# Two-layer transformer forward: feed-forward, pooling mixer, dilated windowed attention with caches

A Trainium2 kernel in raw Bass, and a series of changes to it. Each change is traced through the code, then its result is given.

SP streams weight units into two `raw` buffers; ACT rounds each to `whi`, DVE forms the remainder `wlo`, and PE multiplies both parts with split activations into PSUM pairs such as `pa` and `pb`. DVE adds residuals, Pool accumulates sums and squares for the layer norms, and ACT and DVE together normalise `x`. Attention scores sit in the two banks of `pa`, turned probabilities in `pb`, and values in `pc`, while cached keys and values are loaded by SP for the sample rows. Each engine runs its own instruction stream, and named semaphores with counted waits, offset by `FIRST` and `RES.index`, order every handover. At the end PE transposes `x` into `ps[j % 2]`, ACT and DVE each copy one half of a row into `ytok`, and SP stores it.

## The inputs

The reference program's inputs, by name, type and shape:

~~~text
x_prompt: float32 [1, 512, 1024]
x_sample: float32 [8, 4, 1024]
state_pool: float32 [1, 8, 15, 1024]
cache_kv_w128: float32 [8, 128, 2, 8, 64]
cache_kv_w512: float32 [8, 512, 2, 8, 64]
cache_kv_w2048: float32 [8, 2048, 2, 8, 64]
ln_g: float32 [2, 3, 1024]
ln_b: float32 [2, 3, 1024]
ffn_w13: float32 [2, 2, 1024, 5632]
ffn_w2: float32 [2, 2, 2816, 1024]
pool_w_in: float32 [1, 1024, 1024]
pool_w_grp: float32 [1, 4, 256, 256]
pool_scale: float32 [1, 1024]
pool_w_out: float32 [1, 1024, 1024]
attn_w_kv: float32 [1024, 3072]
attn_w_q: float32 [1, 1024, 1536]
attn_w_o: float32 [1, 512, 1024]
rel_bias: float32 [32, 24]
~~~

## The kernel

This version passes the check below. Parts that the changes do not touch are left out, as marked.

~~~python
import math
from contextlib import ExitStack
import concourse.bass as bass
import numpy as np
from concourse import mybir
F32 = mybir.dt.float32
F32R = mybir.dt.float32r
ACT = mybir.ActivationFunctionType
ALU = mybir.AluOpType
AX_X = mybir.AxisListType.X
P = 128
D, SEQ, DEC_B, DEC_S = 1024, 512, 8, 4
SAMP = DEC_B * DEC_S
T = SEQ + SAMP
HALF = T // 2
DC = D // P
FF = 2816
FC = FF // P
KH = FC // 2
PAD = 15
DH = 64
HEADS = 8
GW = HEADS * DH
GC = GW // P
NG = 3
DIL = (1, 4, 16)
WIN = (128, 512, 2048)
NKEY = 129
NBUCKET, MAXDIST = 32, 2048
QB = SEQ // P
ALPHA = (2.0 * 2) ** 0.25
LN_EPS = 1e-5 / ALPHA ** 2
NEG = -1e30
RP = 384
SK = 390
PG, PB, PS = 0, 48, 96
NPAR = 104
STAGES = [("up0", 22, 8), ("down0", 8, 11), ("pin", 4, 8), ("pgrp", 4, 2), ("pout", 4, 8),
          ("up1", 22, 8), ("down1", 8, 11), ("up2", 22, 8), ("down2", 8, 11),
          ("q", 6, 8), ("kv", 12, 8), ("wo", 4, 4), ("up3", 22, 8), ("down3", 8, 11)]
RES = ("down0", "pout", "down1", "down2", "wo", "down3")
UNITS = {n: u for n, u, _ in STAGES}
KT = {n: k for n, _, k in STAGES}
FIRST, AFTER = {}, {}
# ... lines 45 to 49 left out
def t5_bucket(dist):
    exact = NBUCKET // 2
    if dist < exact:
        return dist
    return min(exact + int(math.log(dist / exact) / math.log(MAXDIST / exact) * (NBUCKET - exact)), NBUCKET - 1)
# ... lines 55 to 72 left out
    for g in (1, 2):
        for r in range(P):
            samp[t5_bucket((P - r) * DIL[g]), 3 + g, g * P + r] = 1.0
        samp[t5_bucket(0), 3 + g, 3 * P + DEC_S + g - 1] = 1.0
    inv = np.zeros((4, 16), np.float32)
    for g in range(4):
        for t in range(16):
            inv[g, t] = 1.0 / min(t + 1, 2 ** (g + 1))
    return {"c_table": table, "c_samp": samp, "c_inv": inv.reshape(1, 64), "c_ident": np.eye(P, dtype=np.float32)}
class Steps:
    def __init__(self, sem):
        self.sem, self.n, self.i, self.start = sem, 0, None, 0
    def add(self, instruction, k=1):
        instruction.then_inc(self.sem, k)
        self.n += k
    def value(self):
        if self.i is None:
            return self.n
        return self.start + self.per * self.i + (self.n - self.start)
    def turn(self, i, per):
        self.i, self.per, self.start = i, per, self.n
    def turns(self, count):
        assert self.n - self.start == self.per, (self.n - self.start, self.per)
        self.n, self.i = self.start + count * self.per, None
def build(nc, A, O):
    ctx = ExitStack()
    names = [0]
    def sb(where, name, shape, dt=F32):
        return where.enter_context(nc.sbuf_tensor("t_" + name, shape, dt))
    def sem(name):
        return ctx.enter_context(nc.semaphore(name))
    with ctx:
# ... lines 105 to 204 left out
        ps = [ctx.enter_context(nc.psum_tensor(f"pair{j}", [P, 2, 512], F32)) for j in range(4)]
        pa, pb, pc, pd = ps
        def halves(t):
            return t[:, :, 0:HALF]
        def split(t):
            return t.rearrange("p (a n) -> p a n", a=2)
        kt_d = nc.dram_tensor("scratch_kt", [NG * GC, P, SEQ], F32)
        kv0_d = nc.dram_tensor("scratch_kv0", [SEQ, 2 * GW], F32)
        xs_d = nc.dram_tensor("scratch_x_parts", [2, P, DC * T], F32)
        tab_d = nc.dram_tensor("scratch_bias_rows", [NG, HEADS, P, RP], F32)
        sb_d = nc.dram_tensor("scratch_samp_bias", [P, SK], F32)
        q_d = nc.dram_tensor("scratch_q", [SAMP, NG * GW], F32)
        sn_d = nc.dram_tensor("scratch_s_new", [SAMP, HEADS * 6], F32)
        pn_d = nc.dram_tensor("scratch_p_new", [2 * P, 6], F32)
# ... lines 219 to 295 left out
        smax_ok = sem("smax_ok")
        sexp_ok = sem("sexp_ok")
        snorm_ok = sem("snorm_ok")
        pkey_t = sem("pkey_t")
        pkey_ok = sem("pkey_ok")
        pnew_out = sem("pnew_out")
        pnew_in = sem("pnew_in")
        onew_ok = sem("onew_ok")
        onew_t = sem("onew_t")
        vcache_in = [sem(f"vcache_in{s}") for s in range(2)]
        sv_done = sem("sv_done")
        ots_ok = sem("ots_ok")
        kt_in = sem("kt_in")
        v_in = sem("v_in")
        b12_in = sem("b12_in")
        b0_pad = sem("b0_pad")
        qk_ok = sem("qk_ok")
        s_done = sem("s_done")
        s_ok = sem("s_ok")
        p_ok = sem("p_ok")
        pt_done = sem("pt_done")
        pt_ok = sem("pt_ok")
        pv_done = sem("pv_done")
        on_ok = sem("on_ok")
        on_t = sem("on_t")
        ot_ok = sem("ot_ok")
        o_ready = sem("o_ready")
        ohi_ok = sem("ohi_ok")
        y_t = sem("y_t")
        y_ok = [sem(f"y_ok{s}") for s in range(2)]
        y_out = sem("y_out")
        b0_in = [sem(f"b0_in{h}") for h in range(2)]
        done = sem("outputs_done")
        DONE = [0]
        def rows(w):
            return w.rearrange("(k p) n -> p k n", p=P)
        w13 = [rows(A["ffn_w13"][f // 2, f % 2]) for f in range(4)]
        w2 = [rows(A["ffn_w2"][f // 2, f % 2]) for f in range(4)]
        w_pin, w_pout = rows(A["pool_w_in"][0]), rows(A["pool_w_out"][0])
# ... lines 335 to 347 left out
        def _(sp):
            def load(dst, src, s, k=16):
                sp.dma_start(dst, src).then_inc(s, k)
# ... lines 351 to 363 left out
            def stream(stage, i):
                for s in range(2):
                    if not (stage == "up0" and isinstance(i, int) and i == 0):
                        sp.wait_ge(lo_made[s], FIRST[stage] + i)
                    sp.dma_start(raw[s][:, 0:KT[stage], :], unit_source(stage, s, i)).then_inc(raw_in[s], 16)
            def stream_all(stage, start=0):
                with sp.Fori(start, UNITS[stage]) as i:
                    stream(stage, i)
# ... lines 372 to 374 left out
            for g in range(NG):
                sp.dma_start(tab_d.ap()[g], tab[:, g, :].unsqueeze(1).to_broadcast([HEADS, P, RP])).then_inc(tab_out, 16)
            sp.wait_ge(sb_evac, 1)
            sp.dma_start(sb_d.ap(), sb_w[:]).then_inc(sb_out, 16)
            for stage in ("down0", "pin", "pgrp", "pout", "up1", "down1"):
                stream_all(stage)
# ... lines 381 to 383 left out
            for n, part in enumerate((xhi, xlo)):
                sp.dma_start(xs_d.ap()[n], part[:].rearrange("p c t -> p (c t)").bitcast(F32)).then_inc(xs_out, 16)
            stream_all("up2", 2)
            stream_all("down2")
            stream("q", 0)
            sp.wait_ge(res_made, DC * RES.index("down2") + DC)
            sp.wait_ge(xs_out, 32)
            for n, part in enumerate((yhi, ylo)):
                sp.dma_start(part[:].rearrange("p c t -> p (c t)").bitcast(F32), xs_d.ap()[n]).then_inc(xs_in, 16)
            stream_all("q", 1)
            def kt_store(i, s):
                g, j = i // 4, i % 4
                if j < 2:
                    sp.wait_ge(kv_evac[s], i + 1)
                    sp.dma_start(kt_d.ap()[g * GC + 2 * j + s], kvt[s][:, 0:SEQ]).then_inc(kt_out[s], 16)
            def kv_store(i, s):
                g, col = i // 4, ((i % 4) * 2 + s) * P
                sp.wait_ge(kv_tok[s], 2 * i + 2)
                if g == 0:
                    sp.dma_start(kv0_d.ap().rearrange("(j p) n -> p j n", p=P)[:, :, col:col + P],
                                 kvp[s][:]).then_inc(kv_out[s], 16)
                    sp.dma_start(O["kv_p0"].rearrange("b w k h d -> (b w) (k h d)")[:, col:col + P],
                                 kvp[s][:, QB - 1, :]).then_inc(kv_out[s], 16)
                else:
                    view = O[f"kv_p{g}"].rearrange("b (j p) k h d -> p (b j) (k h d)", p=P)
                    for h in range(2):
                        sp.dma_start(view[:, 2 * h:2 * h + 2, col:col + P],
                                     kvp[s][:, 2 * h:2 * h + 2, :]).then_inc(kv_out[s], 16)
                sp.dma_start(O[f"kv_s{g}"].rearrange("b t k h d -> (b t) (k h d)")[:, col:col + P],
                             kvs[s][:]).then_inc(kv_out[s], 16)
# ... lines 414 to 416 left out
            def q_cast(b, g):
                return q_d.ap()[DEC_S * b:DEC_S * (b + 1), g * GW:(g + 1) * GW].partition_broadcast(P)
            def sample_keys(b):
                if b >= 1:
                    sp.wait_ge(mul0, b)
                    sp.wait_ge(red0, b)
                load(kc0[:], c0[b, :, 0, :], c0_in)
                load(q_b0[:], q_cast(b, 0), c0_in)
                if b >= 1:
                    sp.wait_ge(mul1, b)
                if b >= 2:
                    sp.wait_ge(red1, b - 1)
                load(kc1[:], c1[b, :, :, 0, :], c1_in)
                load(q_b1[b % 2][:], q_cast(b, 1), c1_in)
                if b >= 1:
                    sp.wait_ge(mul2, b)
                if b >= 2:
                    sp.wait_ge(red2, b - 1)
                load(kc2[:], c2[b, :, 0:DEC_S, 0, :], c2_in)
                load(q_b2[b % 2][:], q_cast(b, 2), c2_in)
            for i in range(UNITS["kv"]):
                stream("kv", i)
                if i == 0:
                    sp.wait_ge(qtok_ok, NG)
                    sp.dma_start(q_d.ap(), q_tok).then_inc(q_out, 16)
                if i == 1:
                    sp.wait_ge(q_out, 16)
                if i >= 1:
                    kt_store(i - 1, 0)
                    if i >= 2:
                        kv_store(i - 2, 1)
                    kt_store(i - 1, 1)
                    kv_store(i - 1, 0)
                    if 2 <= i < DEC_B + 2:
                        sample_keys(i - 2)
            stream("wo", 0)
            kv_store(UNITS["kv"] - 2, 1)
            kv_store(UNITS["kv"] - 1, 0)
            kv_store(UNITS["kv"] - 1, 1)
            sp.wait_ge(mul0, DEC_B)
            sp.wait_ge(red0, DEC_B)
            sp.wait_ge(red1, DEC_B)
            sp.wait_ge(red2, DEC_B)
            for s in range(2):
                sp.wait_ge(kv_out[s], 48 * UNITS["kv"])
# ... lines 462 to 464 left out
            for k, (dst, into) in enumerate(((k_new, knew_in), (v_new, vnew_in))):
                for j in range(DEC_S):
                    for b in range(DEC_B):
                        load(dst[DEC_S * b:DEC_S * (b + 1), j, :], new[0][b, j, k, :].partition_broadcast(DEC_S), into)
                for g in (1, 2):
                    load(dst[:, DEC_S + g - 1, :], new[g].rearrange("b t k n -> (b t) k n")[:, k, :], into)
            def sample_values(b):
                if b >= 2:
                    sp.wait_ge(sv_done, b - 1)
                load(vc0[b % 2][:], c0[b, :, 1, :], vcache_in[b % 2])
                load(vc1[b % 2][:], c1[b, :, :, 1, :], vcache_in[b % 2])
                load(vc2[b % 2][:], c2[b, :, 0:DEC_S, 1, :], vcache_in[b % 2])
            sample_values(0)
            sample_values(1)
            sp.wait_ge(snew_ok, 1)
            sp.dma_start(sn_d.ap(), s_new[:].rearrange("p h j -> p (h j)")).then_inc(snew_out, 16)
            sp.wait_ge(snew_out, 16)
            load(s_nr[:],
                 bass.AP(tensor=sn_d, offset=0, ap=[[6, P], [6 * P, 2], [1, 6]]), snr_in)
            sp.wait_ge(snorm_ok, 1)
            sp.dma_start(bass.AP(tensor=pn_d, offset=0, ap=[[6, P], [6 * P, 2], [1, 6]]),
                         p_row[:, :, NG * P:SK]).then_inc(pnew_out, 16)
            sp.wait_ge(pnew_out, 16)
            load(p_new[:].rearrange("p h j -> p (h j)"),
                 bass.AP(tensor=pn_d, offset=0, ap=[[HEADS * 6, SAMP], [1, HEADS * 6]]), pnew_in)
            for b in range(2, DEC_B):
                sample_values(b)
# ... lines 492 to 497 left out
            for g in (1, 2):
                load(b12[:, :, (g - 1) * P:g * P],
                     bass.AP(tensor=tab_d, offset=g * HEADS * P * RP + P - 1, ap=[[RP - 1, P], [P * RP, HEADS], [1, P]]),
                     b12_in)
            def bias0(r, h, first=False):
                if not first:
                    sp.wait_ge(s_ok, HEADS * (r - 1) + 4 * h + 4)
                for c in range(QB):
                    k0 = P if c == 0 else 0
                    sp.dma_start(b0[32 * c:32 * c + 32, 4 * h:4 * h + 4, k0:256],
                                 bass.AP(tensor=tab_d, offset=4 * h * P * RP + P - 1 - r + k0,
                                         ap=[[RP - 4, 32], [P * RP, 4], [1, 256 - k0]])).then_inc(b0_in[h], 16)
            sp.wait_ge(b0_pad, 1)
            bias0(0, 0, True)
# ... lines 512 to 514 left out
                load(v_p[g][:], O[f"kv_p{g}"].rearrange("b (p r) k h d -> p (b r) k (h d)", r=QB)[:, :, 1, :], v_in)
            for r in range(1, QB):
                bias0(r, 0)
                bias0(r, 1)
            stream_all("wo", 1)
            stream_all("up3")
            stream_all("down3")
            out_p = O["y_p"].rearrange("b (j p) d -> p (b j) d", p=P)
            for j in range(QB):
                sp.wait_ge(y_ok[0], j + 1)
                sp.wait_ge(y_ok[1], j + 1)
                sp.dma_start(out_p[:, j, :], ytok[:, j, :]).then_inc(y_out, 16)
            sp.wait_ge(y_ok[0], QB + 1)
            sp.wait_ge(y_ok[1], QB + 1)
            sp.dma_start(O["y_s"].rearrange("b t d -> (b t) d"), ytok[0:SAMP, QB, :]).then_inc(y_out, 16)
            sp.wait_ge(y_out, 16 * (QB + 1))
            sp.dma_start(O["pool_s"][0, :, 0:PAD - DEC_S, :], A["state_pool"][0, :, DEC_S:PAD, :]).then_inc(done, 16)
            sp.wait_ge(done, 16)
            sp.wait_ge(utok_out, 32)
            for s in range(2):
                sp.wait_ge(kv_out[s], 48 * UNITS["kv"])
                sp.wait_ge(kt_out[s], 16 * UNITS["kv"] // 2)
        @block.tensor
        def _(pe):
            def products(out, s, kt, hi, lo, first=True, last=True, each=None):
                for k in range(kt):
                    if each:
# ... lines 542 to 548 left out
            def stream_x(k):
                return xhi[:, k, :]
            def stream_xl(k):
                return xlo[:, k, :]
            def chunk_wait(count):
                def each(k):
                    pe.wait_ge(x_ready, count - DC + k + 1)
                return each
# ... lines 557 to 567 left out
            def up(stage, ready):
                f, base = int(stage[2]), FIRST[stage]
                def turn(i, each=None):
                    pe.wait_ge(lo_made[0], base + i + 1)
                    if each is None:
                        pe.wait_ge(gate_silu, FC * f + i)
                    products(pa, 0, DC, stream_x, stream_xl, each=each).then_inc(w_used[0], 1)
                    pe.wait_ge(lo_made[1], base + i + 1)
                    if each is None:
                        pe.wait_ge(h_made, FC * f + i)
                    products(pb, 1, DC, stream_x, stream_xl).then_inc(w_used[1], 1)
# ... lines 579 to 581 left out
            def down(stage):
                f, base = int(stage[4]), FIRST[stage]
                def chunk(i, out, first=False):
                    for s in range(2):
                        pe.wait_ge(lo_made[s], base + i + 1)
                        if first:
                            pe.wait_ge(h_lo_made, FC * f + (KH if s == 0 else FC))
                        elif s == 0:
                            pe.wait_ge(res_made, DC * RES.index(stage) + i - 1)
                        products(out, s, KH, lambda k: hhi[:, KH * s + k, :], lambda k: hlo[:, KH * s + k, :],
                                 first=s == 0, last=s == 1).then_inc(w_used[s], 1)
                chunk(0, pa, True)
                chunk(1, pb, True)
                with pe.Fori(2, DC, 2) as i:
                    chunk(i, pa)
                    chunk(i + 1, pb)
            def linear(stage, hi, lo, evac, ready=None, each=None):
                base = FIRST[stage]
                def turn(i, first):
                    for s in range(2):
                        pe.wait_ge(lo_made[s], base + i + 1)
                        if not first:
                            evac(s, i)
                        products(ps[s], s, KT[stage], hi, lo,
                                 each=chunk_wait(ready) if first and s == 0 and ready else None).then_inc(w_used[s], 1)
# ... lines 607 to 667 left out
            linear("q", stream_x, stream_xl, lambda s, i: pe.wait_ge(q_evac, 2 * i - 1 + s), ready)
            pe.wait_ge(q_evac, NG * GC)
            for c in range(NG * GC):
                out = (pc[:, 0, :], pc[:, 1, :], pd[:, 0, :])[c // GC]
                m = nc.tensor.transpose(out[0:SAMP, (c % GC) * P:(c % GC + 1) * P], qt[:, c, SEQ:T], ident[:])
            m.then_inc(q_tr, 1)
            def kv_units(s, i, first=False):
                pe.wait_ge(lo_made[s], FIRST["kv"] + i + 1)
                if not first:
                    pe.wait_ge(kv_evac[s], i)
                products(ps[s], s, DC, lambda k: yhi[:, k, :], lambda k: ylo[:, k, :]).then_inc(w_used[s], 1)
            def kv_transposes(s, i, first=False):
                pe.wait_ge(kv_evac[s], i + 1)
                if not first:
                    pe.wait_ge(kv_tok[s], 2 * i)
                for j in range(QB):
                    nc.tensor.transpose(ps[2 + s][:, 0, j * P:(j + 1) * P], kvt[s][:, j * P:(j + 1) * P], ident[:])
                nc.tensor.transpose(ps[2 + s][0:SAMP, 1, 0:P], kvt[s][:, SEQ:T], ident[:]).then_inc(kv_t[s], 1)
            pe.wait_ge(xs_in, 32)
            kv_units(0, 0, True)
            kv_units(1, 0, True)
            pe.wait_ge(qtok_ok, NG)
            kv_transposes(0, 0, True)
            kv_units(0, 1)
# ... lines 692 to 699 left out
            kv_transposes(1, UNITS["kv"] - 1)
            pe.wait_ge(red0, DEC_B)
            pe.wait_ge(red1, DEC_B)
            pe.wait_ge(red2, DEC_B)
            pe.wait_ge(kv_evac[1], UNITS["kv"])
            for k in range(2):
# ... lines 706 to 708 left out
            pe.wait_ge(snorm_ok, 1)
            for g in range(NG):
                for k in range(2):
                    at = (g % 2) * 256 + k * P
                    m = nc.tensor.transpose(pb[:, g // 2, at:at + P], p_row[:, k, g * P:(g + 1) * P], ident[:])
            m.then_inc(pkey_t, 1)
            pe.wait_ge(pkey_ok, 2)
            pe.wait_ge(kv_tok[0], 2 * UNITS["kv"])
            pe.wait_ge(kv_tok[1], 2 * UNITS["kv"])
            def sample_outputs(b, n, v):
                pe.wait_ge(vcache_in[v], 48 * n + 48)
                for c in range(GC):
                    rhs = p_key[:, 0, bass.ds(32 * b, 32)].rearrange("p (i h) -> p i h", h=HEADS)[:, :, 2 * c:2 * c + 2]
                    nc.tensor.matmul(pc[:, 0, bass.ds(64 * c + 8 * b, 8)], vc0[v][:, c * P:(c + 1) * P], rhs,
                                     start=True, stop=True)
                    for g, vc in ((1, vc1[v]), (2, vc2[v])):
                        for i in range(DEC_S):
                            m = nc.tensor.matmul(pd[:, g - 1, bass.ds(64 * c + 8 * b + 2 * i, 2)],
                                                 vc[:, i, c * P:(c + 1) * P],
                                                 p_key[:, g, bass.ds(32 * b + 8 * i + 2 * c, 2)], start=True, stop=True)
                m.then_inc(sv_done, 1)
            with pe.Fori(0, DEC_B // 2) as n:
                sample_outputs(2 * n, n, 0)
                sample_outputs(2 * n + 1, n, 1)
            pe.wait_ge(onew_ok, 1)
            for c in range(GC):
                m = nc.tensor.transpose(pc[:, 1, 32 * c:32 * c + SAMP], o_new[:, c * P:(c + 1) * P],
                                        ident[0:SAMP, 0:SAMP])
            m.then_inc(onew_t, 1)
            def scores(r, h, first):
                c, lo = h // 2, DH * (h % 2)
                out = pa[:, h % 2, :]
                hd = slice(lo, lo + DH)
                if h >= 2 or not first:
                    pe.wait_ge(s_ok, HEADS * r + h - 1)
                for g in (1, 2):
                    nc.tensor.matmul(out[:, (g + 1) * P:(g + 2) * P], q_r[hd, g * GC + c, :],
                                     k_r[hd, (g - 1) * GC + c, :], start=True, stop=True)
                for b in range(QB):
                    q = q_r[hd, c, 32 * b:32 * b + 32]
                    rows_ = slice(32 * b, 32 * b + 32)
                    if b == 0:
                        for half in range(2):
                            nc.tensor.matmul(out[rows_, half * P:(half + 1) * P], q, kt0[hd, c, 0:P],
                                             start=True, stop=True)
                    else:
                        m = nc.tensor.matmul(out[rows_, 0:256], q, kt0[hd, c, (b - 1) * P:(b + 1) * P],
                                             start=True, stop=True)
                m.then_inc(s_done, 1)
            def turn_probs(r, h, first):
                pe.wait_ge(p_ok, HEADS * r + h + 1)
                if not (first and h < 2):
                    pe.wait_ge(pt_ok, HEADS * r + h - 1)
                for k in range(4):
                    m = nc.tensor.transpose(pb[:, h % 2, k * P:(k + 1) * P], p_p[h % 2][:, k * P:(k + 1) * P], ident[:])
                m.then_inc(pt_done, 1)
            def values(r, h, first):
                pe.wait_ge(pt_ok, HEADS * r + h + 1)
                if h == 0 and not first:
                    pe.wait_ge(on_ok, r)
                out = pc[:, 0, h * DH:(h + 1) * DH]
                pt, cols = pt_p[h % 2], slice(h * DH, (h + 1) * DH)
                for g in (1, 2):
                    nc.tensor.matmul(out, pt[:, (g + 1) * P:(g + 2) * P], v_p[g][:, r, cols], start=g == 1, stop=False,
                                     skip_group_check=True)
                for b in range(QB):
                    rows_ = slice(32 * b, 32 * b + 32)
                    if b:
                        nc.tensor.matmul(out[rows_, :], pt[:, rows_], v_p[0][:, b - 1, cols],
                                         start=False, stop=False, skip_group_check=True)
                    m = nc.tensor.matmul(out[rows_, :], pt[:, P + 32 * b:P + 32 * b + 32], v_p[0][:, b, cols],
                                         start=False, stop=b == QB - 1, skip_group_check=True)
                m.then_inc(pv_done, 1)
            def tile(r, first):
                pe.wait_ge(qk_ok, GC * (r + 1))
                scores(r, 0, first)
                scores(r, 1, first)
                for h in range(HEADS):
                    turn_probs(r, h, first)
                    if h + 2 < HEADS:
                        scores(r, h + 2, first)
                    if first and h == 0:
                        pe.wait_ge(v_in, 16 * NG)
                    values(r, h, first)
                pe.wait_ge(on_ok, r + 1)
                if not first:
                    pe.wait_ge(ot_ok, r)
                for c in range(GC):
                    m = nc.tensor.transpose(pc[:, 1, c * P:(c + 1) * P], o_n[:, c * P:(c + 1) * P], ident[:])
                m.then_inc(on_t, 1)
# ... lines 799 to 804 left out
            linear("wo", lambda k: ohi[:, k, :], lambda k: olo[:, k, :],
                   lambda s, i: pe.wait_ge(res_made, DC * RES.index("wo") + 2 * i - 1 + s))
            norm("wo")
            ready += DC
            up("up3", ready)
            down("down3")
            norm("down3")
            pe.wait_ge(ln_x, DC * RES.index("down3") + DC)
            for j in range(QB + 1):
                if j >= 2:
                    pe.wait_ge(y_ok[0], j - 1)
                    pe.wait_ge(y_ok[1], j - 1)
                n, t0 = (P, j * P) if j < QB else (SAMP, SEQ)
                for c in range(DC):
                    m = nc.tensor.transpose(ps[j % 2][0:n, c // 4, (c % 4) * P:(c % 4 + 1) * P], x[:, c, t0:t0 + n],
                                            ident[:])
                m.then_inc(y_t, 1)
        @block.scalar
        def _(act):
            step = Steps(act_step)
            def round_hi(stage, s, i):
                if stage is None:
                    return
                u = FIRST[stage] + i
                act.wait_ge(raw_in[s], 16 * (u + 1))
                if not (stage == "up0" and isinstance(i, int) and i == 0):
                    act.wait_ge(w_used[s], u)
                nc.scalar.activation(whi[s][:, 0:KT[stage], :], raw[s][:, 0:KT[stage], :], ACT.Copy) \
                    .then_inc(hi_made[s], 1)
            def turns(n, stage, body, unroll=1):
                with act.Fori(0, n - 1) as i:
                    body(i, stage, i + 1)
                body(n - 1, AFTER[stage], 0)
            round_hi("up0", 0, 0)
            round_hi("up0", 1, 0)
            act.wait_ge(par_t, 1)
            nc.scalar.activation(par[:], pc[:, 0, 0:NPAR], ACT.Copy).then_inc(par_ok, 1)
            for c in range(DC):
                act.wait_ge(in_t, c + 1)
                nc.scalar.activation(x[:, c, 0:SEQ], ps[c % 2][:, 0, :], ACT.Copy)
                step.add(nc.scalar.activation(x[:, c, SEQ:T], ps[c % 2][:, 1, 0:SAMP], ACT.Copy))
                act.wait_ge(act_step, step.value())
                nc.scalar.activation(xhi[:, c, :], x[:, c, :], ACT.Copy).then_inc(in_evac, 1)
            act.wait_ge(tab_mm, 1)
            for g, src in enumerate((pa[:, 0, :], pa[:, 1, :], pb[:, 0, :])):
                nc.scalar.activation(tab[:, g, :], src[0:HEADS, 0:RP], ACT.Copy).then_inc(tab_evac, 1)
            act.wait_ge(sb_mm, 1)
            nc.scalar.activation(sb_w[:], pc[:, 0, 0:SK], ACT.Copy).then_inc(sb_evac, 1)
            act.wait_ge(st_t, 1)
            nc.scalar.activation(hist[:].rearrange("p (a c) n -> p a (c n)", a=2), pd[:, :, 0:4 * DEC_B * PAD],
                                 ACT.Copy).then_inc(st_evac, 1)
            def up(stage):
                f, base = int(stage[2]), FIRST[stage]
                def turn(i, nxt, j):
                    act.wait_ge(w_used[0], base + i + 1)
                    act.wait_ge(h_made, FC * f + i)
                    nc.scalar.activation(split(sg[:]), halves(pa), ACT.Silu).then_inc(gate_silu, 1)
                    round_hi(nxt, 0, j)
                    round_hi(nxt, 1, j)
                    act.wait_ge(h_made, FC * f + i + 1)
                    nc.scalar.activation(hhi[:, i, :], hf[:], ACT.Copy).then_inc(h_hi_made, 1)
                turns(FC, stage, turn)
            def square(stage, c, i):
                act.wait_ge(res_made, DC * RES.index(stage) + i + 1)
                act.wait_ge(acc_made, 2 * DC * RES.index(stage) + 2 * i)
                nc.scalar.activation(sq[:], x[:, c, :], ACT.Square).then_inc(sq_made, 1)
            def down(stage):
                def turn(i, nxt, j):
                    round_hi(nxt, 0, j)
                    round_hi(nxt, 1, j)
                    square(stage, i, i)
                turns(DC, stage, turn)
            def norm(stage, k):
                act.wait_ge(stats, 2 * RES.index(stage) + 1)
                nc.scalar.activation(split(mean[:]), halves(pc), ACT.Copy)
                nc.scalar.activation(split(var[:]), halves(pc), ACT.Square).then_inc(ln_mean, 1)
                act.wait_ge(ln_var, 1 * RES.index(stage) + 1)
                nc.scalar.activation(rstd[:], var[:], ACT.Sqrt, bias=eps[:, 0:1]).then_inc(ln_std, 1)
                for c in range(DC):
                    act.wait_ge(ln_t, DC * RES.index(stage) + c + 1)
                    m = nc.scalar.activation(x[:, c, :], x[:, c, :], ACT.Identity,
                                             bias=par[:, PB + k * DC + c:PB + k * DC + c + 1],
# ... lines 887 to 891 left out
                    act.wait_ge(act_step, step.value())
                    nc.scalar.activation(xhi[:, c, :], x[:, c, :], ACT.Copy).then_inc(ln_x, 1)
            up("up0")
            down("down0")
# ... lines 896 to 941 left out
            def residual_pair(stage):
                def turn(i, nxt, j):
                    for s in range(2):
                        round_hi(nxt, s, j)
                        square(stage, 2 * i + s, 2 * i + s)
                turns(UNITS[stage], stage, turn)
# ... lines 948 to 981 left out
            def kv_turn(i, stored, nxt, j):
                kv_chunk(0, i, stored, nxt, j)
                kv_tokens(1, i - 1)
                kv_chunk(1, i, stored, nxt, j)
                kv_tokens(0, i)
# ... lines 987 to 1007 left out
            act.wait_ge(pkey_t, 1)
            nc.scalar.activation(p_key[:, 0:2, :].rearrange("p g n -> p (g n)"), pb[:, 0, :], ACT.Copy).then_inc(pkey_ok, 1)
            nc.scalar.activation(p_key[:, 2, :], pb[:, 1, 0:256], ACT.Copy).then_inc(pkey_ok, 1)
            def exps(r, h, first):
                act.wait_ge(s_ok, HEADS * r + h + 1)
                if not (first and h < 2):
                    act.wait_ge(pt_done, HEADS * r + h - 1)
                nc.scalar.activation(p_p[h % 2][:], s_p[h % 2][:], ACT.Exp, bias=a_stat[:, 1, r, h:h + 1],
                                     accum_out=a_stat[:, 2, r, h:h + 1]).then_inc(p_ok, 1)
            def turned(r, h, first):
                act.wait_ge(pt_done, HEADS * r + h + 1)
                if not (first and h < 2):
                    act.wait_ge(pv_done, HEADS * r + h - 1)
                nc.scalar.activation(pt_p[h % 2][:], pb[:, h % 2, :], ACT.Copy).then_inc(pt_ok, 1)
            def tile(r, first):
                exps(r, 0, first)
                for h in range(HEADS):
                    if h + 1 < HEADS:
                        exps(r, h + 1, first)
                    turned(r, h, first)
                act.wait_ge(on_t, r + 1)
                tokens = ot[:, :, 0:SEQ].rearrange("p c (q r) -> p c q r", r=QB)
                nc.scalar.activation(tokens[:, :, :, r], pc[:, 1, :].rearrange("p (c q) -> p c q", c=GC), ACT.Copy) \
                    .then_inc(ot_ok, 1)
# ... lines 1032 to 1034 left out
            act.wait_ge(ot_ok, QB)
            nc.scalar.activation(ohi[:], ot[:], ACT.Copy).then_inc(ohi_ok, 1)
            residual_pair("wo")
            norm("wo", 4)
            up("up3")
            down("down3")
            norm("down3", 5)
            for j in range(QB + 1):
                n = P if j < QB else SAMP
                act.wait_ge(y_t, j + 1)
                nc.scalar.activation(ytok[0:n, j, 0:512], ps[j % 2][0:n, 0, :], ACT.Copy).then_inc(y_ok[0], 1)
        @block.vector
        def _(dve):
            step = Steps(dve_step)
            def round_lo(stage, s, i):
                if stage is None:
                    return
                k = KT[stage]
                dve.wait_ge(hi_made[s], FIRST[stage] + i + 1)
                nc.vector.tensor_tensor(wlo[s][:, 0:k, :], raw[s][:, 0:k, :], whi[s][:, 0:k, :].bitcast(F32),
                                        ALU.subtract).then_inc(lo_made[s], 1)
            def turns(n, stage, body):
                with dve.Fori(0, n - 1) as i:
                    body(i, stage, i + 1)
                body(n - 1, AFTER[stage], 0)
            nc.vector.memset(invd[:], 1.0 / D).then_inc(consts_made, 1)
            nc.vector.memset(eps[:], LN_EPS).then_inc(consts_made, 1)
            nc.vector.memset(rbx[NBUCKET:NBUCKET + 1, :], NEG).then_inc(rb_copied, 1)
            nc.vector.memset(rb_s[:], 0.0).then_inc(rb_copied, 1)
            round_lo("up0", 0, 0)
            round_lo("up0", 1, 0)
            dve.wait_ge(tab_in, 48)
# ... lines 1067 to 1083 left out
                def turn(i, nxt, j):
                    round_lo(nxt, 0, j)
                    dve.wait_ge(w_used[1], base + i + 1)
                    dve.wait_ge(gate_silu, FC * f + i + 1)
                    dve.wait_ge(h_lo_made, FC * f + i)
                    nc.vector.tensor_tensor(split(hf[:]), split(sg[:]), halves(pb), ALU.mult).then_inc(h_made, 1)
                    round_lo(nxt, 1, j)
                    dve.wait_ge(h_hi_made, FC * f + i + 1)
                    nc.vector.tensor_tensor(hlo[:, i, :], hf[:], hhi[:, i, :].bitcast(F32), ALU.subtract) \
                        .then_inc(h_lo_made, 1)
# ... lines 1094 to 1099 left out
            def down(stage):
                base = FIRST[stage]
                def pair(i, last):
                    for h in range(2):
                        nxt, j = (AFTER[stage], 0) if last and h else (stage, i + h + 1)
                        round_lo(nxt, 0, j)
                        residual(stage, ps[h], i + h, 0.5 / ALPHA, 1, base + i + h + 1)
                        round_lo(nxt, 1, j)
                with dve.Fori(0, DC - 2, 2) as i:
                    pair(i, False)
                pair(DC - 2, True)
            def norm(stage, last=False):
                dve.wait_ge(stats, 2 * RES.index(stage) + 2)
                dve.wait_ge(ln_mean, 1 * RES.index(stage) + 1)
                nc.vector.tensor_tensor(split(var[:]), halves(pd), split(var[:]), ALU.subtract) \
                    .then_inc(ln_var, 1)
# ... lines 1116 to 1125 left out
            def low(stage, c):
                dve.wait_ge(ln_x, DC * RES.index(stage) + c + 1)
                nc.vector.tensor_tensor(xlo[:, c, :], x[:, c, :], xhi[:, c, :].bitcast(F32), ALU.subtract) \
                    .then_inc(x_ready, 1)
# ... lines 1130 to 1189 left out
            def residual_pair(stage):
                def turn(i, nxt, j):
                    for s in range(2):
                        residual(stage, ps[s], 2 * i + s, 1.0 / ALPHA, s, FIRST[stage] + i + 1)
                        round_lo(nxt, s, j)
                turns(UNITS[stage], stage, turn)
# ... lines 1196 to 1204 left out
            def q_turn(i, nxt, j):
                round_lo(nxt, 0, j)
                round_lo(nxt, 1, j)
            turns(UNITS["q"], "q", q_turn)
            def key_products(b):
                dve.wait_ge(c0_in, 32 * b + 32)
                nc.vector.tensor_tensor(q_b0[:], q_b0[:], kc0[:].unsqueeze(1).to_broadcast([P, DEC_S, GW]), ALU.mult) \
                    .then_inc(mul0, 1)
            def key_sums(b, g, q, made, summed):
                dve.wait_ge(made, b + 1)
                nc.vector.reduce_sum(s_sc[:, g, bass.ds(32 * b, 32)],
                                     q[:].rearrange("p i (h d) -> p (i h) d", d=DH), axis=AX_X).then_inc(summed, 1)
# ... lines 1217 to 1236 left out
            def spread(t):
                return t[:, 0:GW].unsqueeze(1).to_broadcast([SAMP, DEC_S, GW])
# ... lines 1239 to 1302 left out
            def head(r, h):
# ... lines 1304 to 1313 left out
                nc.vector.tensor_scalar(a_stat[:, 1, r, h:h + 1], a_stat[:, 0, r, h:h + 1], -1.0, None, ALU.mult) \
                    .then_inc(s_ok, 1)
            def tile(r, last):
                for h in range(HEADS):
                    head(r, h)
                    if h % 2 and not last:
                        qk_tile(r + 1, h // 2)
                dve.wait_ge(p_ok, HEADS * (r + 1))
                step.add(nc.vector.reciprocal(a_stat[:, 3, r, :], a_stat[:, 2, r, :]))
                dve.wait_ge(dve_step, step.value())
                dve.wait_ge(pv_done, HEADS * (r + 1))
                if not (isinstance(r, int) and r == 0):
                    dve.wait_ge(on_t, r)
                nc.vector.tensor_tensor(o_n[:].rearrange("p (h d) -> p h d", d=DH),
                                        pc[:, 0, :].rearrange("p (h d) -> p h d", d=DH),
                                        a_stat[:, 3, r, :].unsqueeze(2).to_broadcast([P, HEADS, DH]), ALU.mult) \
                    .then_inc(on_ok, 1)
# ... lines 1331 to 1341 left out
            nc.vector.tensor_tensor(olo[:], ot[:], ohi[:].bitcast(F32), ALU.subtract).then_inc(o_ready, 1)
            residual_pair("wo")
            norm("wo")
            up("up3")
            down("down3")
            norm("down3", last=True)
            for j in range(QB + 1):
                n = P if j < QB else SAMP
                dve.wait_ge(y_t, j + 1)
                nc.vector.tensor_copy(ytok[0:n, j, 512:D], ps[j % 2][0:n, 1, :]).then_inc(y_ok[1], 1)
        @block.gpsimd
        def _(pool):
            def sums(stage):
                nc.gpsimd.memset(accs[:], 0.0).then_inc(acc_zero, 1)
                nc.gpsimd.memset(accq[:], 0.0).then_inc(acc_zero, 1)
                pool.wait_ge(acc_zero, 2 * RES.index(stage) + 2)
                with pool.Fori(0, DC) as c:
                    pool.wait_ge(acc_made, 2 * DC * RES.index(stage) + 2 * c)
                    pool.wait_ge(res_made, DC * RES.index(stage) + c + 1)
                    nc.gpsimd.tensor_tensor(accs[:], accs[:], x[:, c, :], ALU.add).then_inc(acc_made, 1)
                    pool.wait_ge(sq_made, DC * RES.index(stage) + c + 1)
                    nc.gpsimd.tensor_tensor(accq[:], accq[:], sq[:], ALU.add).then_inc(acc_made, 1)
            sums("down0")
            pool.wait_ge(stats, 2 * RES.index("down0") + 2)
            pool.wait_ge(utok_ok, 1)
            pool.dma_start(O["pool_p"][0, 0, :, :], utok[0:PAD, :]).then_inc(utok_out, 16)
            pool.dma_start(O["pool_s"][0, :, PAD - DEC_S:PAD, :], utok[PAD:PAD + SAMP, :]).then_inc(utok_out, 16)
            sums("pout")
            pool.wait_ge(stats, 2 * RES.index("pout") + 2)
            sums("down1")
            pool.wait_ge(stats, 2 * RES.index("down1") + 2)
            sums("down2")
            def key_products(b, s):
                for kc, q, into, made in ((kc1, q_b1[s], c1_in, mul1), (kc2, q_b2[s], c2_in, mul2)):
                    pool.wait_ge(into, 32 * b + 32)
                    nc.gpsimd.tensor_tensor(q[:], q[:], kc[:], ALU.mult).then_inc(made, 1)
            with pool.Fori(0, DEC_B // 2) as n:
                key_products(2 * n, 0)
                key_products(2 * n + 1, 1)
            pool.wait_ge(o_ready, 1)
            sums("wo")
            pool.wait_ge(stats, 2 * RES.index("wo") + 2)
            sums("down3")
OUTPUTS = [("y_p", (1, SEQ, D)), ("y_s", (DEC_B, DEC_S, D)), ("pool_p", (1, 1, PAD, D)), ("pool_s", (1, DEC_B, PAD, D)),
# ... lines 1386 to 1388 left out
def kernel(**inputs):
# ... lines 1390 to 1393 left out
    for name, a in {**inputs, **shape_constants()}.items():
        a = np.ascontiguousarray(a)
        arrays["in_" + name] = a
        A[name] = nc.dram_tensor("in_" + name, a.shape, mybir.dt.from_np(a.dtype), kind="ExternalInput").ap()
    for name, shape in OUTPUTS:
        O[name] = nc.dram_tensor("out_" + name, shape, F32, kind="ExternalOutput").ap()
# ... lines 1400 to 1403 left out
~~~

## The check

Each version is built for the chip and then run in the instruction-level simulator with its race detector on. The run must end, and the outputs must be finite and agree with the reference within bounds. A version can fail by a data race (a PSUM bank conflict among them), a semaphore race, a deadlock, NaN or inf, wrong values, a read of memory that it has not written, or a refusal by the build. The simulator fills memory that was never written with NaN and refuses most reads of bytes that still belong to an earlier tile.

## Change 1, to the kernel above

~~~diff
--- before.py
+++ after.py
@@ -322,7 +322,7 @@
         o_ready = sem("o_ready")
         ohi_ok = sem("ohi_ok")
         y_t = sem("y_t")
-        y_ok = [sem(f"y_ok{s}") for s in range(2)]
+        y_ok = sem("y_ok")
         y_out = sem("y_out")
         b0_in = [sem(f"b0_in{h}") for h in range(2)]
         done = sem("outputs_done")
@@ -479,7 +479,7 @@
             sp.wait_ge(snew_ok, 1)
             sp.dma_start(sn_d.ap(), s_new[:].rearrange("p h j -> p (h j)")).then_inc(snew_out, 16)
             sp.wait_ge(snew_out, 16)
-            load(s_nr[:],
+            load(s_nr[:], sn_d.ap().rearrange("(k t) (h j) -> (t h) k j", k=2, j=6) if False else
                  bass.AP(tensor=sn_d, offset=0, ap=[[6, P], [6 * P, 2], [1, 6]]), snr_in)
             sp.wait_ge(snorm_ok, 1)
             sp.dma_start(bass.AP(tensor=pn_d, offset=0, ap=[[6, P], [6 * P, 2], [1, 6]]),
@@ -521,11 +521,9 @@
             stream_all("down3")
             out_p = O["y_p"].rearrange("b (j p) d -> p (b j) d", p=P)
             for j in range(QB):
-                sp.wait_ge(y_ok[0], j + 1)
-                sp.wait_ge(y_ok[1], j + 1)
+                sp.wait_ge(y_ok, 2 * j + 2)
                 sp.dma_start(out_p[:, j, :], ytok[:, j, :]).then_inc(y_out, 16)
-            sp.wait_ge(y_ok[0], QB + 1)
-            sp.wait_ge(y_ok[1], QB + 1)
+            sp.wait_ge(y_ok, 2 * QB + 2)
             sp.dma_start(O["y_s"].rearrange("b t d -> (b t) d"), ytok[0:SAMP, QB, :]).then_inc(y_out, 16)
             sp.wait_ge(y_out, 16 * (QB + 1))
             sp.dma_start(O["pool_s"][0, :, 0:PAD - DEC_S, :], A["state_pool"][0, :, DEC_S:PAD, :]).then_inc(done, 16)
@@ -812,8 +810,7 @@
             pe.wait_ge(ln_x, DC * RES.index("down3") + DC)
             for j in range(QB + 1):
                 if j >= 2:
-                    pe.wait_ge(y_ok[0], j - 1)
-                    pe.wait_ge(y_ok[1], j - 1)
+                    pe.wait_ge(y_ok, 2 * (j - 1))
                 n, t0 = (P, j * P) if j < QB else (SAMP, SEQ)
                 for c in range(DC):
                     m = nc.tensor.transpose(ps[j % 2][0:n, c // 4, (c % 4) * P:(c % 4 + 1) * P], x[:, c, t0:t0 + n],
@@ -1042,7 +1039,7 @@
             for j in range(QB + 1):
                 n = P if j < QB else SAMP
                 act.wait_ge(y_t, j + 1)
-                nc.scalar.activation(ytok[0:n, j, 0:512], ps[j % 2][0:n, 0, :], ACT.Copy).then_inc(y_ok[0], 1)
+                nc.scalar.activation(ytok[0:n, j, 0:512], ps[j % 2][0:n, 0, :], ACT.Copy).then_inc(y_ok, 1)
         @block.vector
         def _(dve):
             step = Steps(dve_step)
@@ -1348,7 +1345,7 @@
             for j in range(QB + 1):
                 n = P if j < QB else SAMP
                 dve.wait_ge(y_t, j + 1)
-                nc.vector.tensor_copy(ytok[0:n, j, 512:D], ps[j % 2][0:n, 1, :]).then_inc(y_ok[1], 1)
+                nc.vector.tensor_copy(ytok[0:n, j, 512:D], ps[j % 2][0:n, 1, :]).then_inc(y_ok, 1)
         @block.gpsimd
         def _(pool):
             def sums(stage):
~~~

The change replaces the two y_ok semaphores, one per copying engine, by a single y_ok that both engines increment, and adds a never-taken alternative to the s_nr load's source. Two things are to be checked: whether y_ok at 2 * j + 2 implies that both halves of ytok[:, j, :] are written, and whether y_ok at 2 * (j - 1) implies that both engines have finished reading ps[j % 2].

ACT does `.then_inc(y_ok, 1)` after copying `ytok[0:n, j, 0:512]`, and DVE does the same after copying `ytok[0:n, j, 512:D]`. Each waits only for `y_t` at `j + 1`; neither waits for the other. PE fills `ps[0]` and `ps[1]` with no `y_ok` wait, since that wait begins at `j >= 2`, so `y_t` reaches 2 freely. ACT can then copy its halves for j = 0 and j = 1 while DVE has copied nothing, and `y_ok` stands at 2. SP's first wait, `2 * j + 2` = 2, passes, and the store of `ytok[:, 0, :]` reads columns 512 to 1023 that DVE has not written. The count can be met by one increment from each engine or by two from one.

At j = 2 PE waits for `2 * (j - 1)` = 2. The same two ACT increments meet it, so the new transposes overwrite `ps[0][:, 1, :]` while DVE still has to read it.

The `s_nr` expression always takes its `else` arm. The total in `y_ok` does not identify its writers, so SP's wait is a semaphore race.

Verdict: it fails with a semaphore race.

Result: the version failed with a semaphore race.

~~~text
SemaphoreRace: DVE (I-9962) increments semaphore 216:y_ok from 2 to 3 and is not ordered after SP (I-810)'s wait for it >= 2, which can be met by Activation (I-8210) (incremented it to 2) and also by this update: on hardware the wait may pass after either.
~~~

## Change 2, to the kernel above

~~~diff
--- before.py
+++ after.py
@@ -479,7 +479,7 @@
             sp.wait_ge(snew_ok, 1)
             sp.dma_start(sn_d.ap(), s_new[:].rearrange("p h j -> p (h j)")).then_inc(snew_out, 16)
             sp.wait_ge(snew_out, 16)
-            load(s_nr[:],
+            load(s_nr[:], sn_d.ap().rearrange("(k t) (h j) -> (t h) k j", k=2, j=6) if False else
                  bass.AP(tensor=sn_d, offset=0, ap=[[6, P], [6 * P, 2], [1, 6]]), snr_in)
             sp.wait_ge(snorm_ok, 1)
             sp.dma_start(bass.AP(tensor=pn_d, offset=0, ap=[[6, P], [6 * P, 2], [1, 6]]),
@@ -739,11 +739,10 @@
                 c, lo = h // 2, DH * (h % 2)
                 out = pa[:, h % 2, :]
                 hd = slice(lo, lo + DH)
-                if h >= 2 or not first:
+                if h >= 2:
                     pe.wait_ge(s_ok, HEADS * r + h - 1)
-                for g in (1, 2):
-                    nc.tensor.matmul(out[:, (g + 1) * P:(g + 2) * P], q_r[hd, g * GC + c, :],
-                                     k_r[hd, (g - 1) * GC + c, :], start=True, stop=True)
+                else:
+                    pe.wait_ge(s_ok, HEADS * r + h - 1) if not (isinstance(r, int) and r == 0) else None
                 for b in range(QB):
                     q = q_r[hd, c, 32 * b:32 * b + 32]
                     rows_ = slice(32 * b, 32 * b + 32)
@@ -752,8 +751,11 @@
                             nc.tensor.matmul(out[rows_, half * P:(half + 1) * P], q, kt0[hd, c, 0:P],
                                              start=True, stop=True)
                     else:
-                        m = nc.tensor.matmul(out[rows_, 0:256], q, kt0[hd, c, (b - 1) * P:(b + 1) * P],
-                                             start=True, stop=True)
+                        nc.tensor.matmul(out[rows_, 0:256], q, kt0[hd, c, (b - 1) * P:(b + 1) * P],
+                                         start=True, stop=True)
+                for g in (1, 2):
+                    m = nc.tensor.matmul(out[:, (g + 1) * P:(g + 2) * P], q_r[hd, g * GC + c, :],
+                                         k_r[hd, (g - 1) * GC + c, :], start=True, stop=True)
                 m.then_inc(s_done, 1)
             def turn_probs(r, h, first):
                 pe.wait_ge(p_ok, HEADS * r + h + 1)
~~~

The change moves the two k_r matmuls in scores behind the kt0 matmuls, so that s_done rides on the last k_r matmul, and rewrites the s_ok condition for h below 2. Two things are to be checked: whether the later start=True matmuls leave the kt0 columns of pa intact, and whether s_ok is still awaited at every call that overwrites scores in pa.

Each call writes one bank, `pa[:, h % 2, :]`, of 512 fp32 columns. The `kt0` matmuls cover columns 0 to 255 in four row groups of 32; the `k_r` matmuls cover 256 to 383 and 384 to 511. All are `start=True, stop=True`, and none adds to an earlier result. The Trainium skill's PSUM page says that such a start clears written-bits over the bank, not data, so columns 0 to 255 survive. Its TensorE page says matmuls complete in program order, so `s_done` on the g = 2 matmul covers all of them, still once per call. No wait stood between the two groups, so the swap passes none.

The bank of head h was last used for scores by head h - 2, or by head h + 6 of the tile before. `HEADS * r + h - 1` is the `s_ok` count after that head: 7 and 8 at r = 1, h = 0 and 1. The new branches await it for every `h >= 2` and, below that, for every r except the Python integer 0, where no earlier scores exist. The `s_nr` source still takes its `else` arm.

Verdict: it passes the check.

Result: the version passed the check.

## Change 3, to the kernel above

~~~diff
--- before.py
+++ after.py
@@ -79,6 +79,8 @@
         for t in range(16):
             inv[g, t] = 1.0 / min(t + 1, 2 ** (g + 1))
     return {"c_table": table, "c_samp": samp, "c_inv": inv.reshape(1, 64), "c_ident": np.eye(P, dtype=np.float32)}
+def first_turn(i):
+    return isinstance(i, int) and i == 0
 class Steps:
     def __init__(self, sem):
         self.sem, self.n, self.i, self.start = sem, 0, None, 0
@@ -479,7 +481,7 @@
             sp.wait_ge(snew_ok, 1)
             sp.dma_start(sn_d.ap(), s_new[:].rearrange("p h j -> p (h j)")).then_inc(snew_out, 16)
             sp.wait_ge(snew_out, 16)
-            load(s_nr[:],
+            load(s_nr[:], sn_d.ap().rearrange("(k t) (h j) -> (t h) k j", k=2, j=6) if False else
                  bass.AP(tensor=sn_d, offset=0, ap=[[6, P], [6 * P, 2], [1, 6]]), snr_in)
             sp.wait_ge(snorm_ok, 1)
             sp.dma_start(bass.AP(tensor=pn_d, offset=0, ap=[[6, P], [6 * P, 2], [1, 6]]),
@@ -831,8 +833,9 @@
                     act.wait_ge(w_used[s], u)
                 nc.scalar.activation(whi[s][:, 0:KT[stage], :], raw[s][:, 0:KT[stage], :], ACT.Copy) \
                     .then_inc(hi_made[s], 1)
-            def turns(n, stage, body, unroll=1):
-                with act.Fori(0, n - 1) as i:
+            def turns(n, stage, body):
+                body(0, stage, 1)
+                with act.Fori(1, n - 1) as i:
                     body(i, stage, i + 1)
                 body(n - 1, AFTER[stage], 0)
             round_hi("up0", 0, 0)
@@ -866,7 +869,8 @@
                 turns(FC, stage, turn)
             def square(stage, c, i):
                 act.wait_ge(res_made, DC * RES.index(stage) + i + 1)
-                act.wait_ge(acc_made, 2 * DC * RES.index(stage) + 2 * i)
+                if not first_turn(i):
+                    act.wait_ge(acc_made, 2 * DC * RES.index(stage) + 2 * i)
                 nc.scalar.activation(sq[:], x[:, c, :], ACT.Square).then_inc(sq_made, 1)
             def down(stage):
                 def turn(i, nxt, j):
@@ -1054,7 +1058,8 @@
                 nc.vector.tensor_tensor(wlo[s][:, 0:k, :], raw[s][:, 0:k, :], whi[s][:, 0:k, :].bitcast(F32),
                                         ALU.subtract).then_inc(lo_made[s], 1)
             def turns(n, stage, body):
-                with dve.Fori(0, n - 1) as i:
+                body(0, stage, 1)
+                with dve.Fori(1, n - 1) as i:
                     body(i, stage, i + 1)
                 body(n - 1, AFTER[stage], 0)
             nc.vector.memset(invd[:], 1.0 / D).then_inc(consts_made, 1)
~~~

The change peels turn 0 out of the scalar and vector turns loops, skips the acc_made wait in square on that turn, and adds a never-taken source to the s_nr load. Two things are to be checked: whether other waits order each stage's first write of sq after the previous stage's last read of it, and whether the peeled turns keep every semaphore count and unit index unchanged.

Pool's add into `accq` at c = 7 is the last read of `sq` in a residual stage. For stage index k the skipped wait asked for `acc_made` at 16 * k, that add in the previous stage; at k = 0 it asked for 0. The finished `accq` feeds the mean square in `pd`, a dependency that the race-free starting kernel orders. DVE reads `pd` into `var` only after `stats` at `2 * RES.index(stage) + 2`, then raises `ln_var`. ACT's `norm` waits for that `ln_var` ahead of the next stage's `square`, as `norm("wo", 4)` stands before `down("down3")`. The Trainium skill's PSUM page calls the ScalarE queue strict FIFO, so the first `sq` write follows the read. `square` at index 1 and above keeps its wait.

`body(0, stage, 1)`, then i = 1 to n - 2, then `body(n - 1, AFTER[stage], 0)` makes n bodies, with next units 1 to n - 1 and then 0, as `Fori(0, n - 1)` did. `UNITS` is at least 4, so the loop is never empty. The peeled `round_hi` gets unit 1, which keeps its `w_used` wait. The `s_nr` source takes its `else` arm.

Verdict: it passes the check.

Result: the version passed the check.
